# A change to a kernel

A Trainium2 kernel in Tile. Each change is traced through the code before it is run; then its result is given, and at the end why.

## The inputs

From the reference program:

~~~python
D_MODEL = 1024
BATCH = 1
SEQ = 1024
DEPTH = 2
A_HEADS = 4
A_DK = 128
A_DV = 128
CONV_K = 4
B_HEADS = 4
B_DK = 128
B_DV = 128
CHUNK = 64
C_HEADS = 16
C_KV_HEADS = 4
C_GROUP = C_HEADS // C_KV_HEADS
C_HD = 64
WINDOW = 128
ROPE_THETA = 10000.0
D_FF = 4 * D_MODEL
PLE_DIM = 256
EPS = 1e-6
N_EVEN = (DEPTH + 1) // 2
N_ODD = DEPTH // 2
A_QK = A_HEADS * A_DK
A_V = A_HEADS * A_DV
B_QK = B_HEADS * B_DK
B_V = B_HEADS * B_DV
A_CONV_CH = 2 * A_QK + A_V
A_COLS = 2 * A_QK + A_V + 2 * A_HEADS + A_V
B_COLS = 2 * B_QK + B_V + 2 * B_HEADS + B_V
IN_COLS = A_COLS + B_COLS
MIX_AB = A_V + B_V
C_Q = C_HEADS * C_HD
C_KV = C_KV_HEADS * C_HD
C_COLS = C_Q + 2 * C_KV
kernel_name = "hybrid_deltanet_mlstm_swa_trunk"
F32 = jnp.float32
_drawn_inputs = setup_inputs
def setup_inputs(seed: int = 0) -> dict:
    key = jax.random.key(seed)
    ks = jax.random.split(key, 24)
    nrm = jax.random.normal
    x = nrm(ks[0], (BATCH, SEQ, D_MODEL), F32)
    p = nrm(ks[1], (DEPTH, BATCH, SEQ, PLE_DIM), F32)
    positions = jnp.broadcast_to(jnp.arange(SEQ, dtype=jnp.int32), (BATCH, SEQ))
    norm_gains = 1.0 + 0.05 * nrm(ks[2], (DEPTH, 4, D_MODEL), F32)
    w_in_ab = nrm(ks[3], (N_EVEN, D_MODEL, IN_COLS), F32) * D_MODEL ** -0.5
    conv_a = nrm(ks[4], (N_EVEN, CONV_K, A_CONV_CH), F32) * CONV_K ** -0.5
    a_log = jnp.log(jax.random.uniform(ks[5], (N_EVEN, A_HEADS), F32, 1.0, 16.0))
    dt = jnp.exp(jax.random.uniform(ks[6], (N_EVEN, A_HEADS), F32, np.log(1e-3), np.log(1e-1)))
    dt_bias = dt + jnp.log(-jnp.expm1(-dt))
    norm_a = 1.0 + 0.05 * nrm(ks[7], (N_EVEN, A_DV), F32)
    i_bias_b = 0.1 * nrm(ks[8], (N_EVEN, B_HEADS), F32)
    f_bias_b = 3.0 + 0.5 * nrm(ks[9], (N_EVEN, B_HEADS), F32)
    norm_b = 1.0 + 0.05 * nrm(ks[10], (N_EVEN, B_HEADS, B_DV), F32)
    w_out_ab = nrm(ks[11], (N_EVEN, MIX_AB, D_MODEL), F32) * MIX_AB ** -0.5
    w_qkv_c = nrm(ks[12], (N_ODD, D_MODEL, C_COLS), F32) * D_MODEL ** -0.5
    b_qkv_c = 0.02 * nrm(ks[13], (N_ODD, C_COLS), F32)
    sinks_c = nrm(ks[14], (N_ODD, C_HEADS), F32)
    w_o_c = nrm(ks[15], (N_ODD, C_Q, D_MODEL), F32) * C_Q ** -0.5
    b_o_c = 0.02 * nrm(ks[16], (N_ODD, D_MODEL), F32)
    w_up = nrm(ks[17], (DEPTH, D_MODEL, D_FF), F32) * D_MODEL ** -0.5
    w_down = nrm(ks[18], (DEPTH, D_FF, D_MODEL), F32) * D_FF ** -0.5
    w_ple = nrm(ks[19], (DEPTH, PLE_DIM, D_MODEL), F32) * PLE_DIM ** -0.5
    w_ple_gate = nrm(ks[20], (DEPTH, D_MODEL, D_MODEL), F32) * D_MODEL ** -0.5
    return {"x": x, "p": p, "positions": positions, "norm_gains": norm_gains,
            "w_in_ab": w_in_ab, "conv_a": conv_a, "a_log": a_log, "dt_bias": dt_bias,
            "norm_a": norm_a, "i_bias_b": i_bias_b, "f_bias_b": f_bias_b, "norm_b": norm_b,
            "w_out_ab": w_out_ab, "w_qkv_c": w_qkv_c, "b_qkv_c": b_qkv_c, "sinks_c": sinks_c,
            "w_o_c": w_o_c, "b_o_c": b_o_c, "w_up": w_up, "w_down": w_down,
            "w_ple": w_ple, "w_ple_gate": w_ple_gate}
def setup_inputs(seed=0):
    import zlib
    import numpy as np
    out = dict(_drawn_inputs(seed))
    spreads = {}
    factors = {'i_bias_b': 8.0, 'sinks_c': 3.888}
    for name, (base, spread) in spreads.items():
        noise = np.random.default_rng([zlib.crc32(name.encode()), seed]).standard_normal(out[name].shape)
        drawn = base * np.exp(spread * noise) if base else spread * noise
        out[name] = __import__('jax').numpy.asarray(drawn.astype(out[name].dtype))
    for name, factor in factors.items():
        out[name] = (out[name] * factor).astype(out[name].dtype)
    return out
~~~

## The kernel

This version passes the check below. Parts that the changes do not touch are left out, as marked.

~~~python
from contextlib import ExitStack
import numpy as np
import concourse.bass as bass
import concourse.tile as tile
from concourse import mybir
from concourse._compat import with_exitstack
F32 = mybir.dt.float32
F32R = mybir.dt.float32r
I32 = mybir.dt.int32
AF = mybir.ActivationFunctionType
ALU = mybir.AluOpType
AX = mybir.AxisListType
PSUM = bass.MemoryType.PSUM
DRAM = bass.MemoryType.DRAM
P = 128
T = 1024
D = 1024
KT = D // P
HT = 512
NC = T // P
# ... lines 21 to 32 left out
G_CONV = 64
G_NA = 112
G_NB = 113
G_BQKV = 117
G_BO = 127
G_N = 135
R_GB = 0
R_ALOG = 16
# ... lines 41 to 46 stand in the diff
        nc = self.nc
        self.cp = ctx.enter_context(tc.tile_pool(name="cp", bufs=1))
# ... lines 49 to 55 stand in the diff
        self.par = cp.tile([P, G_N], F32, name="par")
        nc.sync.dma_start(out=self.par, in_=io["par"])
        self.row = cp.tile([P, R_N], F32, name="row")
        nc.sync.dma_start(out=self.row, in_=io["row"].partition_broadcast(P))
        self.ident = self.cst[:, C_ID:C_ID + P]
# ... lines 61 to 64 left out
        self.pw_dram = self.dp.tile([2, 2, KT, P, HT], F32, name="pw_dram")
        self.mix_dram = self.dp.tile([KT, P, T], F32, name="mix_dram")
    def gain(self, layer, j, k):
        c = G_GAIN + (layer * 4 + j) * KT + k
# ... lines 69 to 78 stand in the diff
        raw = self.wp.tile([P, n, P], F32, tag="wraw", name=name + "r", bufs=2)
        nc.sync.dma_start(out=raw, in_=src)
        hi = pool.tile([P, n, P], F32R, tag=tag + "h", name=name + "h")
        lo = pool.tile([P, n, P], F32R, tag=tag + "l", name=name + "l")
        nc.scalar.copy(hi, raw)
        nc.gpsimd.tensor_tensor(lo, raw, hi.bitcast(F32), ALU.subtract)
        return hi, lo
    def mm3(self, ps, w, a, n=KT):
        mm = self.nc.tensor.matmul
        for k in range(n):
            mm(ps, w[0][:, k, :], a[0][:, k, :], start=k == 0, stop=False)
            mm(ps, w[0][:, k, :], a[1][:, k, :], start=False, stop=False)
# ... lines 91 to 101 stand in the diff
        nc.vector.tensor_tensor(u, u, xh, ALU.mult)
        nc.vector.scalar_tensor_tensor(y, u, 1.5, y, ALU.add, ALU.mult)
        return y
    def sumsq(self, pool, srcs, name):
# ... lines 106 to 112 stand in the diff
                nc.vector.tensor_copy(s, q)
# ... lines 114 to 116 left out
    def split(self, hi, lo, x):
        self.nc.scalar.copy(hi, x)
        self.nc.vector.tensor_tensor(lo, x, hi.bitcast(F32), ALU.subtract)
    def prenorm(self, pool, srcs, layer, j, name):
        nc = self.nc
# ... lines 122 to 128 stand in the diff
    def postnorm(self, pool, acc, s, layer, j, old, name, keep):
        nc = self.nc
# ... lines 131 to 161 stand in the diff
        t = pool.tile([P, n], F32, tag="rsqt", name=name + "t", bufs=2)
# ... lines 163 to 169 left out
    def gates(self, pool, hn):
        nc = self.nc
        raw = self.wp.tile([P, KT, P], F32, tag="wraw", name="wgr", bufs=2)
# ... lines 173 to 178 left out
        tiny = self.cp
        grow = pool.tile([16, T], F32, tag="pre", name="grow", bufs=3)
        for h in range(2):
# ... lines 182 to 188 stand in the diff
        gb = self.row[:, R_GB:R_GB + 16]
        nc.vector.tensor_tensor(gt, gp[:, 0:128].rearrange("p (c j) -> p c j", j=16),
# ... lines 191 to 199 left out
        nc.scalar.activation(ex, ex, AF.Exp, scale=-1.0)
        s = tiny.tile([P, NC, 8], F32, name="g_s")
        s2 = tiny.tile([P, NC, 8], F32, name="g_s2")
# ... lines 203 to 220 left out
        rows = []
# ... lines 222 to 228 stand in the diff
            rows.append(r)
# ... lines 230 to 244 stand in the diff
        nc.vector.tensor_copy(last, lps[:, 0:96].rearrange("p (c j) -> p c j", j=12))
# ... lines 246 to 254 left out
        tt = nc.vector.tensor_tensor
# ... lines 256 to 262 left out
        tt(eo[:, 5], eo[:, 4], mprev, ALU.add)
        tt(eo[:, 4], eo[:, 4], w, ALU.add)
        nc.vector.tensor_scalar(eo[:, 6], M, -1.0, None, ALU.mult)
# ... lines 266 to 272 stand in the diff
        self.brow = self.dp.tile([4, 4, T], F32, name="brow_d")
# ... lines 274 to 280 left out
    def proj(self, blk, hn, name):
        w = self.wsplit(self.io["w_in"][blk], "w", name)
        out = []
        for h in range(2):
            ps = self.mmps(f"{name}{h}")
            self.mm3(ps, w, hn[h])
            out.append(ps)
# ... lines 288 to 294 stand in the diff
        nc.sync.dma_start(out=eb, in_=self.brow[kind + 1, hd:hd + 1, :].partition_broadcast(P))
# ... lines 296 to 300 left out
    def conv_silu(self, pool, out, ps, ch, name):
# ... lines 302 to 307 left out
        for j in (2, 1, 0):
            s = 3 - j
            nc.vector.scalar_tensor_tensor(out[:, s:], x[:, :T - s], w[j], out[:, s:], ALU.mult, ALU.add)
# ... lines 311 to 335 stand in the diff
        tt = nc.vector.tensor_tensor
        scr = self.dp.tile([2, 4, NC, 32, 32], F32, tag="scr", name=name + "scr", bufs=2)
# ... lines 338 to 344 stand in the diff
        nc.gpsimd.memset(Yd.rearrange("p i j -> p (i j)")[:, 0:1024:33], 1.0)
        tmp = pool.tile([32, 256], F32, tag="tmpd", name=name + "tmp", bufs=1)
        for j in range(31, 0, -1):
            n = 32 - j
            t = tmp[:, 0:j * n].rearrange("p (i m) -> p i m", m=n)
            tt(t, Dn[:, 0:j, j:j + 1].to_broadcast([32, j, n]), Yd[:, j:j + 1, j:32].to_broadcast([32, j, n]),
# ... lines 351 to 368 stand in the diff
            for c in range(NC):
                mm(wv[e, c, :], N[a, c, e], X[a, c, a], start=True, stop=True)
# ... lines 371 to 382 stand in the diff
            for c in range(NC):
                mm(yv[a, c, :], w1[e, c, :], Y[e, c, e], start=True, stop=True)
        for b in (0, 64):
# ... lines 386 to 425 stand in the diff
                                     accum_out=ss[:, 0, h * 4 + c:h * 4 + c + 1])
            cs = slice(h * 4, h * 4 + 4)
            tt(kd[:, cs, :], ps.rearrange("p (c d) -> p c d", d=P), self.bc(g["eGd"][:, cs, hd:hd + 1]), ALU.mult)
        for h, ps in enumerate(self.transposes(kq[:, 1, :], n + "qt")):
# ... lines 430 to 433 left out
        rs = self.rsqrt_small(pool, ss.rearrange("p a c -> p (a c)"), 16, n + "rs")
        rk, rq = rs[:, 0:8], rs[:, 8:16]
        dd = pool.tile([P, NC], F32, tag="dd", name=n + "dd", bufs=2)
        ik = pool.tile([P, NC, 1], F32, tag="ik", name=n + "ik", bufs=2)
        tt(dd, rk, rk, ALU.mult)
        tt(dd, dd, g["beta"][:, :, hd], ALU.mult)
# ... lines 440 to 452 stand in the diff
                mm(pv[:, j], kq[:, 0, c * P:(c + 1) * P], kq[:, :, c * P:(c + 1) * P], start=True, stop=True)
            for j in range(2):
                c = 2 * i + j
                stt(N[:, c, :], pv[:, j, 0, :], dd[:, c:c + 1], E[:, c, :], ALU.mult, ALU.mult)
# ... lines 457 to 487 stand in the diff
            nc.scalar.copy(osb[:, c, :], p4[:, 0:P])
            nc.scalar.activation(junk, p4[:, 0:P], AF.Square, accum_out=sso[:, c:c + 1])
# ... lines 490 to 492 left out
        tt(q2, rqs, rqs, ALU.mult)
        tt(q2, q2, sso, ALU.mult)
        nc.vector.tensor_scalar(q2, q2, 1.0 / P, EPS, ALU.mult, ALU.add)
# ... lines 496 to 509 stand in the diff
                nc.scalar.activation(dst[:, h * HT:(h + 1) * HT], ps, AF.Copy, scale=s)
        gate = pool.tile([P, T], F32, tag="gate", name=n + "gate", bufs=2)
# ... lines 512 to 528 stand in the diff
                   start=True, stop=True)
# ... lines 530 to 551 stand in the diff
            nc.scalar.copy(osb[:, c, :], p4[:, 0:P])
            nc.scalar.activation(junk, p4[:, 0:P], AF.Square, accum_out=sso[:, c:c + 1])
            nc.vector.tensor_copy(den[:, c:c + 1], p4[:, P:P + 1])
# ... lines 555 to 564 left out
        tt(rho, rho, q2, ALU.mult)
# ... lines 566 to 571 stand in the diff
                x = n0.tile([P, KT, HT], F32, tag="x", name=f"x{h}", bufs=2)
                for k in range(0, KT, 2):
# ... lines 574 to 591 stand in the diff
        for h in range(2):
            acc = self.accp.tile([P, KT, HT], F32, tag="acc", name=f"mix{layer}{h}")
            s = None
            for c in range(KT):
# ... lines 596 to 607 stand in the diff
                    nc.vector.tensor_copy(s, q)
# ... lines 609 to 611 left out
            res.append(self.prenorm(self.tp, [acc[:, k, :] for k in range(KT)], layer, 2, f"mn{layer}{h}"))
        return res
    def mlp(self, layer, hn):
# ... lines 615 to 621 stand in the diff
                      for i in range(G)]
                for h in range(2):
                    hid = []
                    for i in range(G):
# ... lines 626 to 632 stand in the diff
                        hl = mp.tile([P, HT], F32R, tag="hl", name="hl" + n, bufs=4)
                        self.split(hh, hl, r)
                        hid.append((hh, hl))
                    if f0 == 0:
                        acc[h] = self.accp.tile([P, KT, HT], F32, tag="acc", name=f"ff{layer}{h}")
# ... lines 638 to 651 left out
    def ple(self, layer, acc):
        nc = self.nc
        res = []
# ... lines 655 to 663 left out
        for h in range(2):
            a = acc[h]
            for c in range(KT):
                n = f"{layer}{h}{c}"
# ... lines 668 to 676 stand in the diff
                if layer == 1:
                    nc.sync.dma_start(out=self.io["out"][h, :, c, :], in_=a[:, c, :])
# ... lines 679 to 682 left out
    def rope_tables(self, pool):
        nc = self.nc
        stt = nc.vector.scalar_tensor_tensor
        ts = nc.vector.tensor_scalar
        sin = pool.tile([P, T], F32, tag="sin", name="sin", bufs=1)
        cos = pool.tile([P, T], F32, tag="cos", name="cos", bufs=1)
# ... lines 689 to 695 stand in the diff
            ts(a, a, self.cst[:, C_FREQ:C_FREQ + 1], None, ALU.mult)
            ts(n, a, 1.0 / (2.0 * np.pi), magic, ALU.mult, ALU.add)
            ts(n, n, magic, None, ALU.subtract)
# ... lines 699 to 717 left out
    def mixer_c(self, hn):
        nc, tc = self.nc, self.tc
        mm = nc.tensor.matmul
        tt = nc.vector.tensor_tensor
        res = []
        with tc.tile_pool(name="att", bufs=1) as pool:
            sin, cos = self.rope_tables(pool)
            kT, vt = {}, {}
            for h in range(2):
                sl = slice(h * HT, (h + 1) * HT)
                def roped(blk, dst, name):
# ... lines 729 to 736 stand in the diff
                    tt(dst, x, cos[:, sl], ALU.mult)
                    nc.gpsimd.tensor_tensor(xs, xs, sin[:, sl], ALU.mult)
                    tt(dst, dst, xs, ALU.add)
                for kt in range(2):
                    kT[h, kt] = pool.tile([P, HT], F32, tag=f"kT{kt}", name=f"kT{h}{kt}", bufs=2)
                    roped(8 + kt, kT[h, kt], f"k{h}{kt}")
                wv = [self.wsplit(self.io["w_qkv"][10 + i], "w", f"wv{h}{i}") for i in range(2)]
                vt[h] = pool.tile([P, 4, 256], F32, tag="vt", name=f"vt{h}", bufs=2)
# ... lines 745 to 756 left out
                qh = self.accp.tile([P, KT, HT], F32, tag="acc", name=f"qT{h}")
                for kt in range(2):
                    qT = [qh[:, kt * 4 + i, :] for i in range(4)]
                    for i in range(4):
# ... lines 761 to 767 stand in the diff
                        pv = po.rearrange("p (i t) -> p i t", i=4)
                        nc.scalar.copy(oh[:, kt * 4:kt * 4 + 4, js], pv)
                        tt(ol[:, kt * 4:kt * 4 + 4, js], pv, oh[:, kt * 4:kt * 4 + 4, js].bitcast(F32), ALU.subtract)
        return res
    def attend(self, pool, qT, kT, vt, h, kt, kv, j, po):
        nc = self.nc
        mm = nc.tensor.matmul
        n = f"{kt}{kv}{j}"
        jl = j % 4
        rows = slice(kv * 64, kv * 64 + 64)
# ... lines 778 to 788 stand in the diff
                for b, (bh, bj) in enumerate(blocks):
# ... lines 790 to 801 left out
        nm = pool.tile([P, 4], F32, tag="nm", name="nm" + n, bufs=2)
# ... lines 803 to 810 left out
        nc.gpsimd.tensor_tensor(sc[:, :, c0:], sc[:, :, c0:],
                                den.rearrange("p (i o) -> p i o", o=1).to_broadcast([P, 4, 256 - c0]), ALU.mult)
# ... lines 813 to 819 stand in the diff
                nc.scalar.copy(pt[:, b, :], tp)
            else:
                nc.vector.tensor_copy(pt[:, b, :], tp)
        vs = slice((2 * kt + kv) * 64, (2 * kt + kv) * 64 + 64)
        for b, (bh, bj) in enumerate(blocks):
            mm(po[rows, :], vt[bh][:, bj, vs], pt[:, b, :], start=b == 0, stop=b == ns - 1)
    def run(self):
# ... lines 827 to 840 stand in the diff
        hn = self.out_proj(ao, io["w_o"], 1, [self.h_dram[0, 1, h] for h in range(2)],
                           self.par[:, G_BO:G_BO + KT])
# ... lines 843 to 865 left out
def pack(x, p, positions, norm_gains, w_in_ab, conv_a, a_log, dt_bias, norm_a, i_bias_b, f_bias_b, norm_b,
         w_out_ab, w_qkv_c, b_qkv_c, sinks_c, w_o_c, b_o_c, w_up, w_down, w_ple, w_ple_gate):
    def act(a):
        d = a.shape[1]
        return a.T.reshape(d // P, P, 2, HT).transpose(2, 1, 0, 3)
# ... lines 871 to 874 left out
    for hd in range(4):
        order += [hd * P, 512 + hd * P, 1024 + hd * P, 1544 + hd * P]
    for hd in range(4):
# ... lines 878 to 881 left out
    for kt in range(2):
# ... lines 883 to 889 left out
    par = np.concatenate([
        cols(norm_gains.reshape(-1)),
        conv_a[0].T.reshape(12, P, 4).transpose(1, 0, 2).reshape(P, 48),
        cols(norm_a[0]), cols(norm_b[0].reshape(-1)),
        cols(b_qkv_c[0][qkv_cols[:1280]]), cols(b_o_c[0]),
    ], 1)
    row = np.concatenate([zeros4, dt_bias[0], i_bias_b[0], f_bias_b[0], a_log[0], sinks_c[0],
# ... lines 897 to 903 stand in the diff
# ... lines 904 to 917 left out
    io = {k: nc.dram_tensor(k, v.shape, mybir.dt.from_np(v.dtype), kind="ExternalInput").ap()
          for k, v in arrays.items()}
# ... lines 920 to 925 left out
~~~

## The check

Each version is built for the chip and then run in the instruction-level simulator with its race detector on. The run must end, and the outputs must be finite and agree with the reference within bounds. A version can fail by a data race, a semaphore race, a deadlock, NaN or inf, wrong values, a read of memory that it has not written, or a refusal by the build. The simulator fills memory that was never written with NaN and refuses most reads of bytes that still belong to an earlier tile. Tile gives a tile its slot at its first write; tiles of one tag take their slots in the order in which the code first writes them, while other ready work may be reordered; a deadlock over slots is found when the kernel is built.

## Change 1, to the kernel above

~~~diff
--- before.py
+++ after.py
@@ -41,6 +41,7 @@
 R_SINK = 20
 R_BV = 36
 R_N = 292
+PSUM_BUFS = {"mm": 3, "s1": 2, "s2": 2, "s3": 1}
 class Trunk:
     def __init__(self, ctx, tc, io):
         self.ctx, self.tc, self.nc, self.io = ctx, tc, tc.nc, io
@@ -49,7 +50,7 @@
         self.bigp = ctx.enter_context(tc.tile_pool(name="bigp", bufs=4))
         self.wp = ctx.enter_context(tc.tile_pool(name="wp", bufs=3))
         self.dp = ctx.enter_context(tc.tile_pool(name="dp", bufs=1, space=DRAM))
-        self.ps = ctx.enter_context(tc.tile_pool(name="ps", bufs=4, space=PSUM))
+        self.ps = ctx.enter_context(tc.tile_pool(name="ps", bufs=2, space=PSUM))
         cp = self.cp
         self.cst = cp.tile([P, C_N], F32, name="cst")
         nc.sync.dma_start(out=self.cst, in_=io["cst"])
@@ -69,10 +70,10 @@
         return self.par[:, c:c + 1]
     def big(self, name):
         return self.bigp.tile([P, KT, HT], F32R, tag="big", name=name)
+    def psum(self, tag, name):
+        return self.ps.tile([P, HT], F32, tag=tag, name=name, bufs=PSUM_BUFS[tag])
     def mmps(self, name):
-        return self.ps.tile([P, HT], F32, tag="mm", name=name)
-    def smps(self, name):
-        return self.ps.tile([P, HT], F32, tag="sm", name=name)
+        return self.psum("mm", name)
     def wsplit(self, src, tag, name, pool=None, n=KT):
         nc = self.nc
         pool = pool or self.wp
@@ -91,11 +92,11 @@
             mm(ps, w[1][:, k, :], a[0][:, k, :], start=False, stop=k == n - 1)
     def rstd(self, pool, s, name):
         nc = self.nc
-        ps = self.smps(name + "ps")
+        ps = self.psum("s3", name + "ps")
         nc.tensor.matmul(ps, self.ones, s, start=True, stop=True)
         y = pool.tile([P, HT], F32, tag="rstd", name=name + "y", bufs=2)
-        xh = pool.tile([P, HT], F32, tag="t2", name=name + "x")
-        u = pool.tile([P, HT], F32, tag="t2", name=name + "u")
+        xh = pool.tile([P, HT], F32, tag="nt", name=name + "x")
+        u = pool.tile([P, HT], F32, tag="nt", name=name + "u")
         nc.scalar.activation(y, ps, AF.Abs_reciprocal_sqrt, bias=self.epsc, scale=1.0 / D)
         nc.vector.tensor_scalar(xh, ps, -0.5 / D, -0.5 * EPS, ALU.mult, ALU.add)
         nc.vector.tensor_tensor(u, y, y, ALU.mult)
@@ -106,7 +107,7 @@
         nc = self.nc
         s = None
         for k, x in enumerate(srcs):
-            q = pool.tile([P, HT], F32, tag="t2", name=f"{name}q{k}")
+            q = pool.tile([P, HT], F32, tag="nt", name=f"{name}q{k}")
             nc.scalar.activation(q, x, AF.Square)
             if s is None:
                 s = pool.tile([P, HT], F32, tag="ssq", name=f"{name}s", bufs=2)
@@ -122,7 +123,7 @@
         y = self.rstd(pool, self.sumsq(pool, srcs, name), name)
         hi, lo = self.big(name + "h"), self.big(name + "l")
         for k, x in enumerate(srcs):
-            t = pool.tile([P, HT], F32, tag="t2", name=f"{name}t{k}")
+            t = pool.tile([P, HT], F32, tag="nt", name=f"{name}t{k}")
             nc.vector.scalar_tensor_tensor(t, x, self.gain(layer, j, k), y, ALU.mult, ALU.mult)
             self.split(hi[:, k, :], lo[:, k, :], t)
         return hi, lo
@@ -131,31 +132,28 @@
         y = self.rstd(pool, s, name)
         for k in range(KT):
             x = acc[:, k, :]
-            h = pool.tile([P, HT], F32, tag="t2", name=f"{name}o{k}")
+            h = pool.tile([P, HT], F32, tag="nt", name=f"{name}o{k}")
             nc.sync.dma_start(out=h, in_=old[:, k, :])
             nc.vector.scalar_tensor_tensor(x, x, self.gain(layer, j, k), y, ALU.mult, ALU.mult)
             (nc.gpsimd if k % 2 else nc.vector).tensor_tensor(x, x, h, ALU.add)
         if keep is not None:
             nc.sync.dma_start(out=keep, in_=acc)
-    def ple_in(self, pool, layer):
-        nc = self.nc
-        pr = pool.tile([P, 2, T], F32, tag="pin", name=f"pin{layer}", bufs=1)
-        nc.sync.dma_start(out=pr, in_=self.io["pT"][layer])
-        ph = pool.tile([P, 2, T], F32R, tag="pinh", name=f"pinh{layer}", bufs=1)
-        pl = pool.tile([P, 2, T], F32R, tag="pinl", name=f"pinl{layer}", bufs=1)
-        nc.scalar.copy(ph, pr)
-        nc.gpsimd.tensor_tensor(pl, pr, ph.bitcast(F32), ALU.subtract)
-        for q in range(2):
-            w = self.wsplit(self.io["w_ple"][layer, q], "w", f"wple{layer}{q}")
-            wv = [x.rearrange("p (k c) m -> p k c m", k=2) for x in w]
-            for c in range(4):
-                for h in range(2):
-                    ps = self.mmps(f"pw{layer}{q}{c}{h}")
-                    sl = slice(h * HT, h * HT + HT)
-                    self.mm3(ps, [x[:, :, c, :] for x in wv], [ph[:, :, sl], pl[:, :, sl]], n=2)
-                    t = pool.tile([P, HT], F32, tag="pwo", name=f"pwo{layer}{q}{c}{h}", bufs=2)
-                    nc.scalar.activation(t, ps, AF.Copy, scale=0.5)
-                    nc.sync.dma_start(out=self.pw_dram[layer, h, q * 4 + c], in_=t)
+    def ple_in(self, layer):
+        nc = self.nc
+        for h in range(2):
+            pv = [x.rearrange("p (k c) m -> p k (c m)", k=2)
+                  for x in self.wsplit(self.io["pT"][layer, h], "w", f"pin{layer}{h}")]
+            for q in range(2):
+                w = self.wsplit(self.io["w_ple"][layer, q], "w", f"wple{layer}{h}{q}")
+                wv = [x.rearrange("p (k c) m -> p k c m", k=2) for x in w]
+                for c2 in range(2):
+                    t = self.wp.tile([P, 2, HT], F32, tag="wraw", name=f"pwo{layer}{q}{c2}{h}", bufs=2)
+                    for i in range(2):
+                        ps = self.mmps(f"pw{layer}{q}{c2}{i}{h}")
+                        self.mm3(ps, [x[:, :, 2 * c2 + i, :] for x in wv], pv, n=2)
+                        nc.scalar.activation(t[:, i, :], ps, AF.Copy, scale=0.5)
+                    c = q * 4 + c2 * 2
+                    nc.sync.dma_start(out=self.pw_dram[layer, h, c:c + 2].rearrange("c p t -> p c t"), in_=t)
     def rsqrt_small(self, pool, x, n, name):
         nc = self.nc
         y = pool.tile([P, n], F32, tag="rsq", name=name + "y", bufs=3)
@@ -182,7 +180,7 @@
             ps = self.mmps(f"gps{h}")
             self.mm3(ps, (hi, lo), hn[h])
             nc.scalar.copy(grow[:, h * HT:(h + 1) * HT], ps[0:16, :])
-        gp = self.smps("gp")
+        gp = self.psum("s1", "gp")
         for c in range(NC):
             nc.tensor.transpose(gp[:, c * 16:(c + 1) * 16], grow[:, c * P:(c + 1) * P], self.ident[0:16, 0:16])
         gt = tiny.tile([P, NC, 16], F32, name="gt")
@@ -222,7 +220,7 @@
         for nm, src in (("f", gf[:, :, 4:8]), ("i", gt[:, :, 8:12])):
             r = pool.tile([4, T], F32, tag="pre", name=f"row_{nm}", bufs=3)
             for h in range(2):
-                rp = self.smps(f"rp_{nm}{h}")
+                rp = self.psum("s1", f"rp_{nm}{h}")
                 for c in range(4):
                     nc.tensor.transpose(rp[0:4, c * P:(c + 1) * P], src[:, h * 4 + c, :], self.ident)
                 nc.scalar.copy(r[:, h * HT:(h + 1) * HT], rp[0:4, :])
@@ -230,15 +228,15 @@
         m = pool.tile([4, T], F32, tag="th", name="row_m", bufs=1)
         nc.vector.tensor_tensor_scan(m, rows[0], rows[1], 0.0, ALU.add, ALU.max)
         gbm = tiny.tile([P, NC, 12], F32, name="gbm")
-        cps = self.smps("cps")
+        cps = self.psum("s1", "cps")
         nc.tensor.matmul(cps[:, 0:64], self.cst[:, C_TRI:C_TRI + P], gf.rearrange("p c j -> p (c j)"),
                          start=True, stop=True)
         nc.vector.tensor_copy(gbm[:, :, 0:8], cps[:, 0:64].rearrange("p (c j) -> p c j", j=8))
-        mp = self.smps("mp")
+        mp = self.psum("s1", "mp")
         for c in range(NC):
             nc.tensor.transpose(mp[:, c * 4:(c + 1) * 4], m[:, c * P:(c + 1) * P], self.ident[0:4, 0:4])
         nc.vector.tensor_copy(gbm[:, :, 8:12], mp[:, 0:32].rearrange("p (c j) -> p c j", j=4))
-        lps = self.smps("lps")
+        lps = self.psum("s1", "lps")
         nc.tensor.matmul(lps[:, 0:96], self.cst[:, C_SEL:C_SEL + P], gbm.rearrange("p c j -> p (c j)"),
                          start=True, stop=True)
         last = tiny.tile([P, NC, 12], F32, name="g_last")
@@ -266,7 +264,7 @@
         nc.scalar.activation(eo, eo, AF.Exp)
         for i, x in enumerate((G, eo[:, 0], u, eo[:, 3])):
             nc.vector.tensor_copy(br[:, i], x.rearrange("p c j -> p j c"))
-        bp = self.smps("bp")
+        bp = self.psum("s1", "bp")
         nc.tensor.transpose(bp[:, 0:P], br.rearrange("p a j c -> p (a j c)"), self.ident)
         brow = tiny.tile([P, P], F32, name="g_brow")
         nc.vector.tensor_copy(brow, bp[:, 0:P])
@@ -288,7 +286,7 @@
         return out
     def decay(self, pool, kind, col, hd, name):
         nc = self.nc
-        e = pool.tile([P, NC, P], F32, tag="E", name=name + "E", bufs=2)
+        e = pool.tile([P, NC, P], F32, tag="E" + name[0], name=name + "E")
         nc.sync.dma_start(out=e.rearrange("p c t -> p (c t)"),
                           in_=self.brow[kind, hd:hd + 1, :].partition_broadcast(P))
         eb = pool.tile([P, T], F32, tag="pre", name=name + "eb", bufs=3)
@@ -311,25 +309,22 @@
         th = pool.tile([P, T], F32, tag="th", name=name + "th", bufs=1)
         nc.scalar.activation(th, out, AF.Tanh)
         nc.vector.scalar_tensor_tensor(out, th, 1.0, out, ALU.add, ALU.mult)
-    def transposes(self, src, name):
-        res = []
+    def transposes(self, src, name, tag="s1"):
         for h in range(2):
-            ps = self.smps(f"{name}{h}")
-            for c in range(4):
-                nc_ = h * 4 + c
-                self.nc.tensor.transpose(ps[:, c * P:(c + 1) * P], src[:, nc_ * P:(nc_ + 1) * P], self.ident)
-            res.append(ps)
-        return res
+            ps = self.psum(tag, f"{name}{h}")
+            for i in range(4):
+                c = h * 4 + i
+                self.nc.tensor.transpose(ps[:, i * P:(i + 1) * P], src[:, c * P:(c + 1) * P], self.ident)
+            yield ps
     @staticmethod
     def bc(x, n=P):
         return x.to_broadcast([P, x.shape[1], n])
     def finish(self, pool, osb, rho, gate, gcol, hd, name):
         nc = self.nc
         nc.gpsimd.tensor_tensor(osb, osb, self.bc(rho.rearrange("p (c o) -> p c o", o=1)), ALU.mult)
-        tp = self.transposes(osb.rearrange("p c d -> p (c d)"), name + "ot")
-        for h in range(2):
+        for h, tp in enumerate(self.transposes(osb.rearrange("p c d -> p (c d)"), name + "ot", "s2")):
             sl = slice(h * HT, (h + 1) * HT)
-            nc.vector.scalar_tensor_tensor(gate[:, sl], tp[h], gcol, gate[:, sl], ALU.mult, ALU.mult)
+            nc.vector.scalar_tensor_tensor(gate[:, sl], tp, gcol, gate[:, sl], ALU.mult, ALU.mult)
         nc.sync.dma_start(out=self.mix_dram[hd], in_=gate)
     def tri_inverse(self, pool, N, name):
         nc = self.nc
@@ -338,7 +333,7 @@
         for b in range(4):
             sl = slice(32 * b, 32 * b + 32)
             nc.sync.dma_start(out=scr[0, b].rearrange("c i j -> i c j"), in_=N[sl, :, sl])
-        Dn = pool.tile([32, 32, 32], F32, tag="Dn", name=name + "D", bufs=1)
+        Dn = pool.tile([32, 32, 32], F32, tag="th", name=name + "D")
         nc.sync.dma_start(out=Dn, in_=scr[0].rearrange("b c i j -> (b c) i j"))
         Yd = pool.tile([32, 32, 32], F32, tag="Yd", name=name + "Yd", bufs=1)
         nc.gpsimd.memset(Yd, 0.0)
@@ -351,18 +346,17 @@
                ALU.mult)
             tt(Yd[:, 0:j, j:32], Yd[:, 0:j, j:32], t, ALU.subtract)
         nc.sync.dma_start(out=scr[1].rearrange("b c i j -> (b c) i j"), in_=Yd)
-        Y = pool.tile([P, NC, P], F32, tag="Y", name=name + "Y", bufs=2)
+        Y = pool.tile([P, NC, P], F32, tag="Y", name=name + "Y")
         nc.gpsimd.memset(Y, 0.0)
         for b in range(4):
             sl = slice(32 * b, 32 * b + 32)
             nc.sync.dma_start(out=Y[sl, :, sl], in_=scr[1, b].rearrange("c i j -> i c j"))
-        tp = self.transposes(Y.rearrange("p c t -> p (c t)"), name + "yt")
-        X = pool.tile([P, NC, P], F32, tag="osb", name=name + "X", bufs=1)
-        for h in range(2):
-            nc.scalar.copy(X[:, h * 4:h * 4 + 4, :], tp[h].rearrange("p (c t) -> p c t", t=P))
+        X = pool.tile([P, NC, P], F32, tag="osbA", name=name + "X")
+        for h, tp in enumerate(self.transposes(Y.rearrange("p c t -> p (c t)"), name + "yt")):
+            nc.scalar.copy(X[:, h * 4:h * 4 + 4, :], tp.rearrange("p (c t) -> p c t", t=P))
         mm = nc.tensor.matmul
         w1 = pool.tile([P, NC, 32], F32, tag="w1", name=name + "w1", bufs=1)
-        wp = self.smps(name + "wp")
+        wp = self.psum("s1", name + "wp")
         wv = wp[:, 0:256].rearrange("p (c j) -> p c j", j=32)
         for b in (0, 64):
             a, e = slice(b, b + 32), slice(b + 32, b + 64)
@@ -371,12 +365,12 @@
         for b in (0, 64):
             e = slice(b + 32, b + 64)
             nc.scalar.copy(w1[e], wv[e])
-        xp = self.smps(name + "xp")
+        xp = self.psum("s1", name + "xp")
         xv = xp[:, 0:256].rearrange("p (c j) -> p c j", j=32)
         for c in range(NC):
             mm(xv[32:64, c, :], Y[32:64, c, 32:64], w1[32:64, c, :], start=True, stop=True)
         nc.scalar.mul(X[32:64, :, 0:32], xv[32:64], -1.0)
-        yp = self.smps(name + "yp")
+        yp = self.psum("s1", name + "yp")
         yv = yp[:, 0:256].rearrange("p (c j) -> p c j", j=32)
         for b in (0, 64):
             a, e = slice(b, b + 32), slice(b + 32, b + 64)
@@ -386,40 +380,41 @@
             a, e = slice(b, b + 32), slice(b + 32, b + 64)
             nc.scalar.mul(Y[a, :, e], yv[a], -1.0)
         lo, hi = slice(0, 64), slice(64, 128)
-        w2p = self.smps(name + "w2p")
+        w2p = self.psum("s1", name + "w2p")
         w2v = w2p.rearrange("p (c j) -> p c j", j=64)
         for c in range(NC):
             mm(w2v[hi, c, :], N[lo, c, hi], X[lo, c, lo], start=True, stop=True)
         w2 = pool.tile([P, NC, 64], F32, tag="w2", name=name + "w2", bufs=1)
         nc.scalar.copy(w2[hi], w2v[hi])
-        y2p = self.smps(name + "y2p")
+        y2p = self.psum("s1", name + "y2p")
         y2v = y2p.rearrange("p (c j) -> p c j", j=64)
         for c in range(NC):
             mm(y2v[lo, c, :], w2[hi, c, :], Y[hi, c, hi], start=True, stop=True)
         nc.scalar.mul(Y[lo, :, hi], y2v[lo], -1.0)
         return Y
-    def head_a(self, pool, hd, hn):
+    def head_a_in(self, pool, hd, hn):
         nc, g = self.nc, self.g
         n = f"a{hd}"
         mm = nc.tensor.matmul
         tt = nc.vector.tensor_tensor
         stt = nc.vector.scalar_tensor_tensor
-        kq = pool.tile([P, 2, T], F32, tag="kq", name=n + "kq", bufs=2)
+        kq = pool.tile([P, 2, T], F32, tag="kqA", name=n + "kq", bufs=2)
         vT = pool.tile([P, T], F32, tag="pre", name=n + "vT", bufs=3)
         self.conv_silu(pool, kq[:, 0, :], self.proj(hd * 4 + 1, hn, n + "k"), 4 + hd, n + "k")
         self.conv_silu(pool, kq[:, 1, :], self.proj(hd * 4, hn, n + "q"), hd, n + "q")
         self.conv_silu(pool, vT, self.proj(hd * 4 + 2, hn, n + "v"), 8 + hd, n + "v")
-        zp = self.proj(hd * 4 + 3, hn, n + "z")
-        gate = pool.tile([P, T], F32, tag="gate", name=n + "gate", bufs=2)
-        for h in range(2):
-            nc.scalar.activation(gate[:, h * HT:(h + 1) * HT], zp[h], AF.Copy, scale=0.5)
-        th = pool.tile([P, T], F32, tag="th", name=n + "zth", bufs=1)
-        nc.scalar.activation(th, gate, AF.Tanh)
-        stt(gate, th, 1.0, gate, ALU.add, ALU.mult)
+        return kq, vT
+    def head_a_mid(self, pool, hd, st):
+        nc, g = self.nc, self.g
+        n = f"a{hd}"
+        mm = nc.tensor.matmul
+        tt = nc.vector.tensor_tensor
+        stt = nc.vector.scalar_tensor_tensor
+        kq, vT = st
         E, eb = self.decay(pool, 0, g["negG"], hd, n)
         ss = pool.tile([P, 2, NC], F32, tag="ss", name=n + "ss", bufs=2)
-        junk = pool.tile([P, P], F32, tag="junk", name=n + "junk", bufs=1)
-        kd = pool.tile([P, NC, P], F32, tag="kt", name=n + "kd", bufs=2)
+        junk = self.junk
+        kd = pool.tile([P, NC, P], F32, tag="ktA", name=n + "kd")
         for h, ps in enumerate(self.transposes(kq[:, 0, :], n + "kt")):
             for c in range(4):
                 nc.scalar.activation(junk, ps[:, c * P:(c + 1) * P], AF.Square,
@@ -440,13 +435,13 @@
         tt(ik[:, :, 0], rk, ss[:, 0, :], ALU.mult)
         rqs = pool.tile([P, NC], F32, tag="rqs", name=n + "rqs", bufs=2)
         nc.vector.tensor_scalar(rqs, rq, P ** -0.5, None, ALU.mult)
-        vs = pool.tile([P, NC, P], F32, tag="vt", name=n + "vs", bufs=2)
+        vs = pool.tile([P, NC, P], F32, tag="vtA", name=n + "vs")
         for h, ps in enumerate(self.transposes(vT, n + "vt")):
             cs = slice(h * 4, h * 4 + 4)
             tt(vs[:, cs, :], ps.rearrange("p (c d) -> p c d", d=P), self.bc(ik[:, cs, :]), ALU.mult)
         N = pool.tile([P, NC, P], F32, tag="N", name=n + "N", bufs=1)
         for i in range(4):
-            ps = self.smps(f"{n}kk{i}")
+            ps = self.psum("s1", f"{n}kk{i}")
             pv = ps.rearrange("p (c a t) -> p c a t", c=2, a=2)
             for j in range(2):
                 c = 2 * i + j
@@ -457,31 +452,51 @@
             tt(E[:, 2 * i:2 * i + 2, :], E[:, 2 * i:2 * i + 2, :], pv[:, :, 1, :], ALU.mult)
         nc.gpsimd.tensor_tensor(kq[:, 1, :], kq[:, 1, :], eb, ALU.mult)
         Y = self.tri_inverse(pool, N, n)
-        osb = pool.tile([P, NC, P], F32, tag="osb", name=n + "osb", bufs=1)
+        return dict(kq=kq, dd=dd, rqs=rqs, vs=vs, kd=kd, E=E, Y=Y)
+    def head_a_gate(self, pool, hd, hn):
+        nc = self.nc
+        n = f"a{hd}"
+        zp = self.proj(hd * 4 + 3, hn, n + "z")
+        gate = pool.tile([P, T], F32, tag="gate", name=n + "gate", bufs=2)
+        for h in range(2):
+            nc.scalar.activation(gate[:, h * HT:(h + 1) * HT], zp[h], AF.Copy, scale=0.5)
+        th = pool.tile([P, T], F32, tag="th", name=n + "zth", bufs=1)
+        nc.scalar.activation(th, gate, AF.Tanh)
+        nc.vector.scalar_tensor_tensor(gate, th, 1.0, gate, ALU.add, ALU.mult)
+        return gate
+    def head_a_out(self, pool, hd, st, gate):
+        nc, g = self.nc, self.g
+        n = f"a{hd}"
+        mm = nc.tensor.matmul
+        tt = nc.vector.tensor_tensor
+        stt = nc.vector.scalar_tensor_tensor
+        kq, dd, rqs, vs, kd, E, Y = (st[k] for k in ("kq", "dd", "rqs", "vs", "kd", "E", "Y"))
+        junk = self.junk
+        osb = pool.tile([P, NC, P], F32, tag="osbA", name=n + "osb")
         sso = pool.tile([P, NC], F32, tag="sso", name=n + "sso", bufs=2)
         S = None
         for c in range(NC):
             cs = slice(c * P, (c + 1) * P)
             r = vs[:, c, :]
             if S is not None:
-                p1 = self.smps(f"{n}p{c}")
+                p1 = self.psum("s2", f"{n}p{c}")
                 mm(p1[:, 0:P], kq[:, 0, cs], S, start=True, stop=True)
                 rt = pool.tile([P, P], F32, tag="r", name=f"{n}r{c}", bufs=2)
                 stt(rt, p1[:, 0:P], g["negeG"][:, c, hd:hd + 1], r, ALU.mult, ALU.add)
                 r = rt
-            p2 = self.smps(f"{n}u{c}")
+            p2 = self.psum("s2", f"{n}u{c}")
             mm(p2[:, 0:P], Y[:, c, :], r, start=True, stop=True)
             vh = pool.tile([P, P], F32, tag="vh", name=f"{n}vh{c}", bufs=2)
             nc.vector.tensor_scalar(vh, p2[:, 0:P], dd[:, c:c + 1], None, ALU.mult)
             if c < NC - 1:
-                p3 = self.smps(f"{n}s{c}")
+                p3 = self.psum("s2", f"{n}s{c}")
                 mm(p3[:, 0:P], kd[:, c, :], vh, start=True, stop=True)
                 Sn = pool.tile([P, P], F32, tag="S", name=f"{n}S{c}", bufs=3)
                 if S is None:
                     nc.vector.tensor_copy(Sn, p3[:, 0:P])
                 else:
                     stt(Sn, S, g["eGl"][:, c, hd:hd + 1], p3[:, 0:P], ALU.mult, ALU.add)
-            p4 = self.smps(f"{n}o{c}")
+            p4 = self.psum("s3", f"{n}o{c}")
             if S is not None:
                 mm(p4[:, 0:P], kq[:, 1, cs], S, start=True, stop=False)
             mm(p4[:, 0:P], E[:, c, :], vh, start=S is None, stop=True)
@@ -496,14 +511,11 @@
         rho = self.rsqrt_small(pool, q2, NC, n + "rho")
         tt(rho, rho, rqs, ALU.mult)
         self.finish(pool, osb, rho, gate, self.par[:, G_NA:G_NA + 1], hd, n)
-    def head_b(self, pool, hd, hn):
-        nc, g = self.nc, self.g
+    def head_b_in(self, pool, hd, hn):
+        nc = self.nc
         n = f"b{hd}"
-        mm = nc.tensor.matmul
-        tt = nc.vector.tensor_tensor
-        stt = nc.vector.scalar_tensor_tensor
         base = 16 + hd * 4
-        kq = pool.tile([P, 2, T], F32, tag="kq", name=n + "kq", bufs=2)
+        kq = pool.tile([P, 2, T], F32, tag="kqB", name=n + "kq")
         vT = pool.tile([P, T], F32, tag="pre", name=n + "vT", bufs=3)
         for dst, blk, s in ((kq[:, 0, :], 1, 1.0), (kq[:, 1, :], 0, P ** -0.5), (vT, 2, 1.0)):
             for h, ps in enumerate(self.proj(base + blk, hn, f"{n}{blk}")):
@@ -512,17 +524,25 @@
         for h, ps in enumerate(self.proj(base + 3, hn, n + "og")):
             nc.scalar.activation(gate[:, h * HT:(h + 1) * HT], ps, AF.Tanh, scale=0.5)
         nc.gpsimd.tensor_scalar(gate, gate, 1.0, 1.0, ALU.mult, ALU.add)
+        return kq, vT, gate
+    def head_b_out(self, pool, hd, st):
+        nc, g = self.nc, self.g
+        n = f"b{hd}"
+        mm = nc.tensor.matmul
+        tt = nc.vector.tensor_tensor
+        stt = nc.vector.scalar_tensor_tensor
+        kq, vT, gate = st
         E, eb = self.decay(pool, 2, g["w"], hd, n)
-        kw = pool.tile([P, NC, P], F32, tag="kt", name=n + "kw", bufs=2)
-        for h, ps in enumerate(self.transposes(kq[:, 0, :], n + "kt")):
+        kw = pool.tile([P, NC, P], F32, tag="ktB", name=n + "kw")
+        for h, ps in enumerate(self.transposes(kq[:, 0, :], n + "kt", "s2")):
             cs = slice(h * 4, h * 4 + 4)
             tt(kw[:, cs, :], ps.rearrange("p (c d) -> p c d", d=P), self.bc(g["kws"][:, cs, hd:hd + 1]), ALU.mult)
-        ve = pool.tile([P, NC, P + 1], F32, tag="vt", name=n + "ve", bufs=2)
+        ve = pool.tile([P, NC, P + 1], F32, tag="vtB", name=n + "ve")
         nc.gpsimd.memset(ve[:, :, P:P + 1], 1.0)
-        for h, ps in enumerate(self.transposes(vT, n + "vt")):
+        for h, ps in enumerate(self.transposes(vT, n + "vt", "s2")):
             nc.scalar.copy(ve[:, h * 4:h * 4 + 4, 0:P], ps.rearrange("p (c d) -> p c d", d=P))
         for i in range(2):
-            ps = self.smps(f"{n}kk{i}")
+            ps = self.psum("s2", f"{n}kk{i}")
             for j in range(4):
                 c = 4 * i + j
                 mm(ps[:, j * P:(j + 1) * P], kq[:, 0, c * P:(c + 1) * P], kq[:, 1, c * P:(c + 1) * P],
@@ -530,22 +550,22 @@
             ev = E[:, 4 * i:4 * i + 4, :]
             tt(ev, ev, ps.rearrange("p (c t) -> p c t", t=P), ALU.mult)
         nc.gpsimd.tensor_tensor(kq[:, 1, :], kq[:, 1, :], eb, ALU.mult)
-        osb = pool.tile([P, NC, P], F32, tag="osb", name=n + "osb", bufs=1)
+        osb = pool.tile([P, NC, P], F32, tag="osbB", name=n + "osb")
         sso = pool.tile([P, NC], F32, tag="sso", name=n + "sso", bufs=2)
         den = pool.tile([P, NC], F32, tag="den", name=n + "den", bufs=2)
-        junk = pool.tile([P, P], F32, tag="junk", name=n + "junk", bufs=1)
+        junk = self.junk
         S = None
         for c in range(NC):
             cs = slice(c * P, (c + 1) * P)
             if c < NC - 1:
-                p3 = self.smps(f"{n}s{c}")
+                p3 = self.psum("s2", f"{n}s{c}")
                 mm(p3[:, 0:P + 1], kw[:, c, :], ve[:, c, :], start=True, stop=True)
                 Sn = pool.tile([P, P + 1], F32, tag="S", name=f"{n}S{c}", bufs=3)
                 if S is None:
                     nc.vector.tensor_copy(Sn, p3[:, 0:P + 1])
                 else:
                     stt(Sn, S, g["sc"][:, c, hd:hd + 1], p3[:, 0:P + 1], ALU.mult, ALU.add)
-            p4 = self.smps(f"{n}o{c}")
+            p4 = self.psum("s3", f"{n}o{c}")
             if S is not None:
                 mm(p4[:, 0:P + 1], kq[:, 1, cs], S, start=True, stop=False)
             mm(p4[:, 0:P + 1], E[:, c, :], ve[:, c, :], start=S is None, stop=True)
@@ -566,6 +586,10 @@
         self.finish(pool, osb, rho, gate, self.nb[:, hd:hd + 1], 4 + hd, n)
     def mixer_ab(self):
         nc, tc = self.nc, self.tc
+        self.cw = self.cp.tile([P, 48], F32, name="cw")
+        nc.vector.tensor_scalar(self.cw, self.par[:, G_CONV:G_CONV + 48], 0.5, None, ALU.mult)
+        self.nb = self.cp.tile([P, 4], F32, name="nb")
+        nc.vector.tensor_scalar(self.nb, self.par[:, G_NB:G_NB + 4], 0.5, None, ALU.mult)
         with tc.tile_pool(name="n0", bufs=4) as n0:
             xt = []
             for h in range(2):
@@ -574,18 +598,21 @@
                     nc.sync.dma_start(out=x[:, k:k + 2, :], in_=self.io["xT"][h, :, k:k + 2, :])
                 xt.append(x)
             hn = [self.prenorm(n0, [xt[h][:, k, :] for k in range(KT)], 0, 0, f"hn0{h}") for h in range(2)]
-            for layer in range(2):
-                self.ple_in(n0, layer)
-        self.cw = self.cp.tile([P, 48], F32, name="cw")
-        nc.vector.tensor_scalar(self.cw, self.par[:, G_CONV:G_CONV + 48], 0.5, None, ALU.mult)
-        self.nb = self.cp.tile([P, 4], F32, name="nb")
-        nc.vector.tensor_scalar(self.nb, self.par[:, G_NB:G_NB + 4], 0.5, None, ALU.mult)
+        self.ple_in(0)
         with tc.tile_pool(name="ab", bufs=1) as pool:
+            self.junk = pool.tile([P, P], F32, name="junk")
             self.gates(pool, hn)
-            for hd in range(4):
-                self.head_a(pool, hd, hn)
-            for hd in range(4):
-                self.head_b(pool, hd, hn)
+            a = None
+            for i in range(5):
+                p = self.head_a_in(pool, i, hn) if i < 4 else None
+                if i > 0:
+                    b = self.head_b_in(pool, i - 1, hn)
+                    self.head_b_out(pool, i - 1, b)
+                    gate = self.head_a_gate(pool, i - 1, hn)
+                    self.head_a_out(pool, i - 1, a, gate)
+                if i < 4:
+                    a = self.head_a_mid(pool, i, p)
+        self.ple_in(1)
     def out_proj(self, src, w, layer, old, bias):
         nc = self.nc
         res = []
@@ -596,12 +623,11 @@
                 wt = self.wsplit(w[c], "w", f"wo{layer}{h}{c}")
                 ps = self.mmps(f"mo{layer}{h}{c}")
                 self.mm3(ps, wt, src[h])
-                b = 0.0 if bias is None else bias[:, c:c + 1]
                 if bias is None:
                     nc.scalar.copy(acc[:, c, :], ps)
                 else:
-                    nc.scalar.activation(acc[:, c, :], ps, AF.Identity, bias=b)
-                q = self.tp.tile([P, HT], F32, tag="t2", name=f"moq{layer}{h}{c}")
+                    nc.scalar.activation(acc[:, c, :], ps, AF.Identity, bias=bias[:, c:c + 1])
+                q = self.tp.tile([P, HT], F32, tag="sq", name=f"moq{layer}{h}{c}", bufs=3)
                 nc.scalar.activation(q, acc[:, c, :], AF.Square)
                 if s is None:
                     s = self.tp.tile([P, HT], F32, tag="ssq", name=f"mos{layer}{h}", bufs=2)
@@ -615,7 +641,7 @@
         nc, tc = self.nc, self.tc
         acc = [None, None]
         G = 2
-        with tc.tile_pool(name=f"mlp{layer}", bufs=4) as mp:
+        with tc.tile_pool(name=f"mlp{layer}", bufs=3) as mp:
             for f0 in range(0, NFF, G):
                 up = [self.wsplit(self.io["w_up"][layer, f0 + i], "w", f"wu{layer}{f0 + i}") for i in range(G)]
                 dn = [self.wsplit(self.io["w_down"][layer, f0 + i], "wd", f"wd{layer}{f0 + i}", pool=mp)
@@ -626,7 +652,7 @@
                         n = f"{layer}_{f0 + i}_{h}"
                         ps = self.mmps("up" + n)
                         self.mm3(ps, up[i], hn[h])
-                        r = self.tp.tile([P, HT], F32, tag="t2", name="r" + n)
+                        r = mp.tile([P, HT], F32, tag="r", name="r" + n, bufs=2)
                         nc.scalar.activation(r, ps, AF.Relu)
                         nc.vector.tensor_tensor(r, r, r, ALU.mult)
                         hh = mp.tile([P, HT], F32R, tag="hh", name="hh" + n, bufs=4)
@@ -668,9 +694,9 @@
                 w = self.wsplit(self.io["w_gate"][layer, c], "w", "wg" + n)
                 ps = self.mmps("pg" + n)
                 self.mm3(ps, w, res[h])
-                th = self.tp.tile([P, HT], F32, tag="t2", name="pth" + n)
+                th = self.tp.tile([P, HT], F32, tag="sq", name="pth" + n, bufs=3)
                 nc.scalar.activation(th, ps, AF.Tanh, scale=0.5)
-                pw = self.tp.tile([P, HT], F32, tag="t2", name="ppw" + n)
+                pw = self.tp.tile([P, HT], F32, tag="sq", name="ppw" + n, bufs=3)
                 nc.sync.dma_start(out=pw, in_=self.pw_dram[layer, h, c])
                 nc.vector.scalar_tensor_tensor(th, th, 1.0, pw, ALU.add, ALU.mult)
                 nc.vector.tensor_tensor(a[:, c, :], a[:, c, :], th, ALU.add)
@@ -689,7 +715,7 @@
         magic = 12582912.0
         for h in range(2):
             sl = slice(h * HT, (h + 1) * HT)
-            t2 = lambda nm, dt=F32: self.tp.tile([P, HT], dt, tag="t2", name=f"rp_{nm}{h}")
+            t2 = lambda nm, dt=F32: self.tp.tile([P, HT], dt, tag="nt", name=f"rp_{nm}{h}")
             pi, a, n, nh = t2("i", I32), t2("a"), t2("n"), t2("m")
             nc.sync.dma_start(out=pi, in_=self.io["pos"][:, sl].partition_broadcast(P))
             nc.vector.tensor_copy(a, pi)
@@ -729,8 +755,8 @@
                     w = self.wsplit(self.io["w_qkv"][blk], "w", "wq" + name)
                     ps = self.mmps("pq" + name)
                     self.mm3(ps, w, hn[h])
-                    x = self.tp.tile([P, HT], F32, tag="t2", name="rx" + name)
-                    xs = self.tp.tile([P, HT], F32, tag="t2", name="rs" + name)
+                    x = self.tp.tile([P, HT], F32, tag="sq", name="rx" + name, bufs=3)
+                    xs = self.tp.tile([P, HT], F32, tag="sq", name="rs" + name, bufs=3)
                     nc.scalar.activation(x, ps, AF.Identity, bias=self.par[:, G_BQKV + blk:G_BQKV + blk + 1])
                     for b in range(4):
                         nc.sync.dma_start(out=xs[32 * b:32 * b + 32, :], in_=x[32 * (b ^ 1):32 * (b ^ 1) + 32, :])
@@ -761,7 +787,7 @@
                         roped(kt * 4 + i, qT[i], f"q{h}{kt}{i}")
                     for jl in range(4):
                         j = h * 4 + jl
-                        po = self.smps(f"po{j}{kt}")
+                        po = self.psum("s3", f"po{j}{kt}")
                         for kv in range(2):
                             self.attend(pool, qT, kT, vt, h, kt, kv, j, po)
                         js = slice(jl * P, (jl + 1) * P)
@@ -778,11 +804,11 @@
         ns = 1 if j == 0 else 2
         c0 = P * (2 - ns)
         blocks = [(jj // 4, jj % 4) for jj in range(j + 1 - ns, j + 1)]
-        sc = pool.tile([P, 4, 256], F32, tag="sc", name="sc" + n, bufs=2)
+        sc = pool.tile([P, 4, 256], F32, tag="sc", name="sc" + n, bufs=3)
         band = self.cst[:, C_BAND:C_BAND + 256]
         mx = pool.tile([P, 4], F32, tag="mx", name="mx" + n, bufs=2)
         for i2 in range(2):
-            ps = self.smps(f"ps{n}{i2}")
+            ps = self.psum("s1", f"ps{n}{i2}")
             pv = ps.rearrange("p (i s) -> p i s", i=2)
             for i in range(2):
                 q = qT[2 * i2 + i][rows, jl * P:(jl + 1) * P]
@@ -813,7 +839,7 @@
         pt = pool.tile([P, 2, HT], F32, tag="pt", name="pt" + n, bufs=2)
         for b, (bh, bj) in enumerate(blocks):
             lo = c0 + b * P
-            tp = self.smps(f"tp{n}{b}")
+            tp = self.psum("s2", f"tp{n}{b}")
             for i in range(4):
                 nc.tensor.transpose(tp[:, i * P:(i + 1) * P], sc[:, i, lo:lo + P], self.ident)
             if b:
@@ -827,14 +853,13 @@
         nc, tc, io = self.nc, self.tc, self.io
         self.mixer_ab()
         self.accp = self.ctx.enter_context(tc.tile_pool(name="accp", bufs=2))
-        self.tp = self.ctx.enter_context(tc.tile_pool(name="tp", bufs=6))
+        self.tp = self.ctx.enter_context(tc.tile_pool(name="tp", bufs=5))
         mix = [(self.big(f"mxh{h}"), self.big(f"mxl{h}")) for h in range(2)]
-        with tc.tile_pool(name="mxp", bufs=3) as mxp:
-            for k in range(KT):
-                r = mxp.tile([P, T], F32, tag="mr", name=f"mr{k}")
-                nc.sync.dma_start(out=r, in_=self.mix_dram[k])
-                for h in range(2):
-                    self.split(mix[h][0][:, k, :], mix[h][1][:, k, :], r[:, h * HT:(h + 1) * HT])
+        for k in range(KT):
+            r = self.wp.tile([P, T], F32, tag="wraw", name=f"mr{k}", bufs=2)
+            nc.sync.dma_start(out=r, in_=self.mix_dram[k])
+            for h in range(2):
+                self.split(mix[h][0][:, k, :], mix[h][1][:, k, :], r[:, h * HT:(h + 1) * HT])
         hn = self.out_proj(mix, io["w_ab"], 0, [io["xT"][h] for h in range(2)], None)
         hn = self.ple(0, self.mlp(0, hn))
         ao = self.mixer_c(hn)
@@ -897,7 +922,7 @@
                           b_qkv_c[0][1280:1536]])[None]
     return {
         "xT": act(x[0]),
-        "pT": np.stack([p[l, 0].T.reshape(2, P, T).transpose(1, 0, 2) for l in range(2)]),
+        "pT": np.stack([act(p[l, 0]).reshape(2, P, KT, P) for l in range(2)]),
         "pos": positions.reshape(1, T),
         "cst": _constants(), "par": par, "row": row,
         "w_in": w_in_b, "w_g": w_g,
~~~

### Trace

1. Hunks in order. Constants: `PSUM_BUFS` gives mm 3, s1 2, s2 2, s3 1. `ps` pool default becomes 2; `psum()` replaces `smps`. `rstd`, `sumsq`, `prenorm`, `postnorm`: tag `t2` becomes `nt`, the PSUM tile becomes s3. `ple_in`: rewritten through `wsplit` and `wraw`. `gates`: tiles on s1. `decay`: tags `Ea`/`Eb`, one slot. `transposes`: a generator. `finish`: s2. `tri_inverse`: `Dn` on `th`, `Y` one slot, `X` on `osbA`. `head_a` and `head_b`: cut into in/mid/gate/out with A and B tags. `mixer_ab`: new order, shared `junk`, `cw`/`nb` earlier. `out_proj`, `ple`, `roped`: tag `sq`, 3 slots. `mlp`: pool of 3, own `r`. Rope tiles: `nt`, of which `tp` now has 5. `attend`: `sc` 3, `ps` s1, `tp` s2; `po` s3. `run`: `mr` on `wraw`. `pack`: `pT` relaid.

2. PSUM capacity. [P, HT] fp32 is 512 × 4 = 2048 bytes, one bank. 3 + 2 + 2 + 1 = 8, which is the bank count the Trainium skill gives. Each tile still has a bank of its own.

3. `pT` shapes. `act(p[l, 0])` takes [1024, 256]: d = 256, `a.T.reshape(2, P, 2, HT).transpose(2, 1, 0, 3)` gives [h, P, k, 512], channel k·128 + p. `.reshape(2, P, KT, P)` holds the same 1024 numbers per partition as 8 × 128. `io["pT"][layer, h]` is [P, 8, P], which `raw` of [P, n, P] takes. The view `"p (k c) m -> p k (c m)", k=2` has c = 4 and restores [P, 2, 512]. `a[0][:, k, :]` is then channel block k of half h, as before.

4. `ple_in` output indices. For q=0, c2=0: i=0 and 1 use weight columns c=0 and 1, and the DMA covers `c:c + 2` = 0:2. For q=1, c2=1: weight columns 2 and 3, c = 6, blocks 6 and 7. `"c p t -> p c t"` on [2, P, HT] matches `t` [P, 2, HT]. `w_ple` is viewed as before, and both halves of `t` are written before the DMA reads them.

5. Can the w slots run out there? `pv` stays live across q=0 and q=1: pv, w0, w1 are three hi/lo pairs, and `wp` has bufs=3. For h=1 the next pair takes a slot whose readers are earlier in the code. `raw` tiles and `t` share two `wraw` slots of 4096 bytes; no `wsplit` stands between the two writes of `t`. No cycle arises.

6. Which tiles now live across the interleaving? The order for i=0 is in(0), mid(0); for i=1 in(1), b_in(0), b_out(0), gate(0), out(0), mid(1); for i=4 b_in(3), b_out(3), gate(3), out(3). `kqA` needs A0 and A1 together at i=1: bufs=2. A2 comes in in(2), after out(0). `Ea`, `ktA`, `vtA`, `Y` are written in mid(0), read to the end of out(0), and rewritten in mid(1), later in code. One slot each is enough.

7. Tag `pre`, three slots: is there a cycle? `vT` of head A stays from in(1) to mid(1). Between come `vT` of B and `eb` of B: three live. `eb` of A in mid(1) is the fourth, but the last readers of B's two are in b_out(0), earlier. Were slots handed round in turn, `eb` could instead await A's `vT`; the transposes of `vT` and their scaling by `ik` (from `ss`, `rs`) never need `eb`, so that wait ends too. The tile that `conv_silu` loads lies in left-out lines; its life would end within each call.

8. `th`, one slot. in(i) writes three `th`, gate(i-1) one, mid(i) `Dn`, and each is read out before the next first write in code. `Dn` is [32,32,32], 4096 bytes on partitions 0–31, equal to `th` per partition. Its DMA fills all of it, so nothing stale is read. `row_m` in `gates` ends before in(0).

9. `osbA`: `X(i)` is last read in `w2v` inside mid(i); `osb(i)` starts in out(i). `X` is allocated before its loop, but its first write is the ScalarE copy within it. `osbB`, `kqB`, `ktB`, `vtB` begin and end within b_in/b_out of one head. Small tiles `dd`, `rqs` have two slots; `dd` of A0 is read in out(0) before `dd` of A1 is written.

10. Generator `transposes`: every printed consumer evacuates `tp` or `ps` inside the loop body, so a one-at-a-time yield loses nothing. The `qt` body is partly left out; its header already iterates. With s1 at two, `wp`, `xp`, `yp`, `w2p`, `y2p` are read out in sequence.

11. The recurrence. c=0: p2, p3 (s2), p4 (s3). c=1: p1 waits on p2(0), whose reader writes `vh`; p2 waits on p3(0), whose reader writes `Sn`. c=7: no p3. p4 of each c waits for the copy and Square of p4(c-1); those write `osb`, `junk` and `sso` and wait on no later PE work. The B loop is the same with p3 and p4. `S` keeps three slots against two live.

12. `junk` is one tile for both heads, written only by ScalarE as an unused output; Tile tracks the writes and nothing reads it.

13. s3 with one bank in attention: `po` stays through two `attend` calls, which take s1 and s2 only. kv=0 writes rows 0–63, kv=1 rows 64–127: different quadrants, so each `start` clears its own bits. The next `po` waits for `nc.scalar.copy` and `tt` on `pv`. `rstd` takes s3 only before or after attention.

14. `sq` with 3: `x` and `xs` are two live; the next `x` takes the third, the next `xs` waits for the first `x`, whose readers need nothing later. `th`/`pw` in `ple` behave alike. `nt` with 5 in `rope_tables`: four named tiles are printed per h; lines 699 to 717 are left out, so any further one is not visible. `wd` with 3 holds G=2; `r` has two.

15. `mm` with 3: `proj` returns two, the next projection takes the third and then waits on evacuations that do not need it.

16. Space, mixer. `ab`: pre 12288, th 4096, gate 8192, kqA 16384, kqB 8192, E 8192, kt 8192, vt 4096 + 4128, N, Y, Yd 12288, tmpd 1024, osb 8192, w1 1024, w2 2048, S 1632, r and vh 2048, junk 512 make 102528. With `bigp` 65536 and `wp` 32768: 200832, plus about 1 KiB of small tiles. Usable per the Trainium skill is about 208 KiB, 212992, leaving roughly 11 KB for `cp`, whose full size is left out. The old `mlp` already held 65536 + 32768 + 32768 + 20480 + 49152 = 200704 beside the same `cp`. The excess is about 1 KB.

17. Space, later. New `mlp`: `tp` is nt 10240, sq 6144, ssq 4096, rstd 4096 = 24576; `mp` is 24576 + 16384 + 4096 = 45056; the total is 200704 again. Attention: sin/cos 8192, kT 8192, vt 8192, sc 12288, pt 8192 = 45056, the same total plus small tiles. Nothing printed exceeds the limit.

18. Names: `self.cw` and `self.nb` are written before any head; `self.junk` before `gates`. `pw_dram` for layer 1 is written by `ple_in(1)` before `ple` reads it, as DRAM tiles under Tile. `mr` [P, T] is 4096 bytes in `wraw`. `bias[:, c:c + 1]` stays inside the non-None branch.

19. Weighing: no printed line yields a fault. The riskiest new access is head A's `vT` and `kqA` held over all of head B; three `pre` slots and `bufs=2` on `kqA` close it. What remains is `cp` space and the hidden rope tiles. The forecast is a pass.

Verdict before the run: it passes the check (chance of passing: 86 in 100).

### Result

The version passed the check.

## Why change 1 passed

A near version deadlocked:

~~~text
DeadlockException: Deadlock detected!
Tile a1Y_1463 (needed by I-1464, InstMemset from kernel.py::350) is waiting for a slot of tag 'Y' of pool 'ab' (bufs=1); all of that tag's slots are held by a0Y_987.
Tile b1ve_2915 (needed by I-2916, InstMemset from kernel.py::533) is waiting for a slot of tag 'vtB' of pool 'ab' (bufs=1); all of that tag's slots are held by b0ve_1814.
Tile a1E_1276 (needed by I-1277, InstDMACopy from kernel.py::290) is waiting for a slot of tag 'Ea' of pool 'ab' (bufs=1); all of that tag's slots are held by a0E_800.
[cut]
~~~

From that version to this one:

~~~diff
--- before.py
+++ after.py
@@ -404,4 +404,12 @@
         self.conv_silu(pool, kq[:, 1, :], self.proj(hd * 4, hn, n + "q"), hd, n + "q")
         self.conv_silu(pool, vT, self.proj(hd * 4 + 2, hn, n + "v"), 8 + hd, n + "v")
+        return kq, vT
+    def head_a_mid(self, pool, hd, st):
+        nc, g = self.nc, self.g
+        n = f"a{hd}"
+        mm = nc.tensor.matmul
+        tt = nc.vector.tensor_tensor
+        stt = nc.vector.scalar_tensor_tensor
+        kq, vT = st
         E, eb = self.decay(pool, 0, g["negG"], hd, n)
         ss = pool.tile([P, 2, NC], F32, tag="ss", name=n + "ss", bufs=2)
@@ -595,13 +603,14 @@
             self.junk = pool.tile([P, P], F32, name="junk")
             self.gates(pool, hn)
-            a = [None] * 4
+            a = None
             for i in range(5):
-                if i < 4:
-                    a[i] = self.head_a_in(pool, i, hn)
+                p = self.head_a_in(pool, i, hn) if i < 4 else None
                 if i > 0:
                     b = self.head_b_in(pool, i - 1, hn)
                     self.head_b_out(pool, i - 1, b)
                     gate = self.head_a_gate(pool, i - 1, hn)
-                    self.head_a_out(pool, i - 1, a[i - 1], gate)
+                    self.head_a_out(pool, i - 1, a, gate)
+                if i < 4:
+                    a = self.head_a_mid(pool, i, p)
         self.ple_in(1)
     def out_proj(self, src, w, layer, old, bias):
~~~

The easiest place to break is the one-slot tags `Ea`, `ktA`, `vtA`, `Y` and `osbA`, whose head 0 tiles (except `X`, finished earlier) serve until `head_a_out(0)`. `a = self.head_a_mid(pool, i, p)` stands after `self.head_a_out(pool, i - 1, a, gate)`. So head 1's `head_a_mid`, with the `decay` and `tri_inverse` that it calls, first writes those tags after the code's last reads of head 0's tiles, among them `mm(p4[:, 0:P], E[:, c, :], vh, ...)` and `mm(p2[:, 0:P], Y[:, c, :], r, ...)`. Of the tiles handed on to head 1's later parts, only `kq` and `vT` are written in the code before `head_a_out(0)`, on `kqA` (two slots) and `pre` (three).

The near version kept the mid part inside `head_a_in`, called before `head_a_out(0)`. Its message matches: `a1Y_1463` waits for `a0Y_987`, and `a1E_1276` for `a0E_800`.

Reordering likely could not rescue it. On `osbA`, head 1's `X` comes before head 0's `osb` in the code and needs head 1's `Y`, which waits for head 0's. Head 0's `Y` is freed only when its recurrence ends, and that drains `p4`, one bank, into `osb`. The rule, stated with the check, is that tiles of one tag are first written in code order. The `b1ve_2915` wait is likely a consequence; the cut message does not show its path.

On a chip. No chip run of this version is shown, and a pass in the simulator leaves that open.

The trace in hindsight. Step 6 decided it: "One slot each is enough", because `mid(1)` follows `out(0)`; step 9 adds `osbA`. Step 19 ranked `vT` and `kqA` as riskiest, while the near run failed at `Y` and `Ea`, which step 6 had closed. The recounts agree: eight banks, 102528 bytes in `ab`, 200832 with `bigp` and `wp`, and 200704 in both later phases. Step 7 rested partly on unseen `conv_silu` lines and a supposed slot rotation, step 14 on hidden rope tiles, step 16 on the hidden size of `cp`. The pass settles those doubts for the build and the simulator.

To carry over. When heads are software-pipelined over one-slot tags, check that each tag's first write for the next head stands in the code after the last read of whichever of the previous head's tiles are already written on that tag, and give an extra slot only to tiles that cross the gap.
